# A change to a kernel

A Trainium2 kernel in raw Bass. Each change is traced through the code before it is run; then its result is given, and at the end why.

## The inputs

From the reference program:

~~~python
D_MODEL = 1024
BATCH = 1
SEQ = 512
DEPTH = 2
N_EVEN = (DEPTH + 1) // 2
N_ODD = DEPTH // 2
M_WIDTH = D_MODEL // 2
M_HEADS = 4
M_HEAD_DIM = M_WIDTH // M_HEADS
M_CONV = 4
QKV_BLOCK = 4
M_CHUNK = 64
S_WIDTH = D_MODEL // 2
S_GROUP = 16
S_GROUPS = S_WIDTH // S_GROUP
S_STATE = 64
DT_MIN = 1e-3
DT_MAX = 1e-1
IN_EVEN = 2 * M_WIDTH + S_WIDTH
MIX_EVEN = M_WIDTH + S_WIDTH
H_EXPAND = 128
H_HEADS = D_MODEL // H_EXPAND
H_WIDTH = H_HEADS * H_EXPAND
H_CHUNK = 64
IN_ODD = 4 * H_WIDTH
D_FF = -(-8 * D_MODEL // (3 * 256)) * 256
EPS = 1e-6
GRID_W = 64
CHUNK = 128
Q_BLOCK = 128
N_HEADS = 8
N_KV_HEADS = 2
HEAD_DIM = 64
GQA_GROUP = N_HEADS // N_KV_HEADS
ATTN_WIDTH = N_HEADS * HEAD_DIM
KV_WIDTH = N_KV_HEADS * HEAD_DIM
SG_HEADS = 8
SG_HEAD_DIM = 64
SG_WIDTH = SG_HEADS * SG_HEAD_DIM
MIX_WIDTH = ATTN_WIDTH + SG_WIDTH
IN_WIDTH = ATTN_WIDTH + 2 * KV_WIDTH + 2 * SG_WIDTH
D_FF_2 = 2816
CONV_W = 3
ROPE_THETA = 10000.0
_drawn_inputs = setup_inputs
def setup_inputs(seed=0):
    out = dict(first_inputs(seed))
    for name, value in second_inputs(seed + 1).items():
        if name != "x":
            out[name + "_2"] = value
    return out
def setup_inputs(seed=0):
    import zlib
    import numpy as np
    out = dict(_drawn_inputs(seed))
    spreads = {}
    factors = {'ab_conv_b': 3.871,
     'ab_a_re': 8.0,
     'ab_b_glu': 8.0,
     'c_lb_raw': 7.497,
     'q_norm_g_2': 7.096,
     'k_norm_g_2': 7.112,
     'sg_norm_g_2': 6.507,
     'sg_b_2': 3.343,
     'conv_b_2': 5.971}
    for name, (base, spread) in spreads.items():
        noise = np.random.default_rng([zlib.crc32(name.encode()), seed]).standard_normal(out[name].shape)
        drawn = base * np.exp(spread * noise) if base else spread * noise
        out[name] = __import__('jax').numpy.asarray(drawn.astype(out[name].dtype))
    for name, factor in factors.items():
        out[name] = (out[name] * factor).astype(out[name].dtype)
    return out
~~~

## The kernel

This version passes the check below. Parts that the changes do not touch are left out, as marked.

~~~python
from contextlib import ExitStack, contextmanager
import numpy as np
import concourse.bass as bass
from concourse import mybir
F32 = mybir.dt.float32
F32R = mybir.dt.float32r
ALU = mybir.AluOpType
ACT = mybir.ActivationFunctionType
AX = mybir.AxisListType
P = 128
SEQ = 512
D = 1024
KD = D // P
TT = SEQ // P
D_FF = 2816
KF = D_FF // P
EPS = 1e-6
# ... lines 18 to 25 left out
M_HEADS = 4
# ... lines 27 to 31 left out
HEAD = 64
# ... lines 33 to 81 left out
class Count:
    def __init__(self):
        self.seen, self.shift = {}, {}
    def __call__(self, sem, by=1):
        self.seen[sem.name] = self.seen.get(sem.name, 0) + by
        return self.now(sem)
    def now(self, sem):
        value = self.seen.get(sem.name, 0)
        return value if sem.name not in self.shift else self.shift[sem.name] + value
    @contextmanager
    def loop(self, eng, times, per):
        before = dict(self.seen)
        with eng.Fori(0, times) as i:
            self.shift = {sem.name: i * by for sem, by in per}
# ... lines 96 to 98 left out
        want = {sem.name: by for sem, by in per}
# ... lines 100 to 102 left out
def program(nc, a, upto):
    ctx = ExitStack()
    with ctx:
# ... lines 106 to 113 left out
        def sem(name):
            return ctx.enter_context(nc.semaphore(name))
# ... lines 116 to 128 left out
        shifted, ident, ones = lead[:, 0:2 * P], lead[:, P:2 * P], lead[:, 2 * P:3 * P]
# ... lines 130 to 137 left out
        eps = place("eps", [P, 1])
        sq_sum = place("sq_sum", [P, SEQ])
        dev = place("dev", [P, TT])
        inv = place("inv", [P, TT])
        warm = place("warm", [P, 1])
        tmp = place("tmp", [P, 4, SEQ])
        small = place("small", [P, 256])
        lstm_w4 = place("lstm_w4", [P, 3, 4, 4])
# ... lines 146 to 148 left out
        def m(name, shape, kb, dt=F32):
            assert M0 + 1024 * kb + 4 * int(np.prod(shape[1:])) <= M1, name
            return place(name, shape, dt, at=M0 + int(1024 * kb))
# ... lines 152 to 163 left out
        xm = m("xm", [P, 4, SEQ], 0)
# ... lines 165 to 177 left out
        s5_k = sq_sum[:].rearrange("p (g w) -> p g w", g=GROUPS)
# ... lines 179 to 181 left out
        s5_ldt = small[:, 152:152 + GROUPS]
# ... lines 183 to 185 left out
        s5_state = hm("s5_state", [P, GROUPS, CH], 8)
        s5_w = hm("s5_w", [P, GROUPS, CH], 16)
        s5_z = hm("s5_z", [P, GROUPS, CH], 24)
        ys_step = hm("ys_step", [P, GROUPS, CH], 16)
        ys = m("ys", [P, 4, SEQ], 64)
# ... lines 191 to 198 stand in the diff
        km = m("km", [P, 4, SEQ], 72)
# ... lines 200 to 208 stand in the diff
        gc = m("gc", [P, 8, SEQ], 0)
        mix_hi = m("mix_hi", [P, 8, SEQ], 32, F32R)
        mix_lo = m("mix_lo", [P, 8, SEQ], 48, F32R)
        c_k = m("c_k", [P, SEQ], 64)
        c_f = m("c_f", [P, SEQ], 66)
# ... lines 214 to 243 left out
        head_dev = small[:, 64:64 + 40]
        gate_dev = small[:, 104:104 + 32]
        top_score = small[:, 136:140]
        shift = small[:, 140:144]
        total = small[:, 144:148]
        share = small[:, 148:152]
        bank = [ctx.enter_context(nc.psum_tensor(f"bank{b}", [P, 512], F32)) for b in range(8)]
        us_dram = nc.dram_tensor("us_dram", [4 * P, STEP, CH], F32, kind="Internal").ap()
        ys_dram = nc.dram_tensor("ys_dram", [4 * P, STEP, CH], F32, kind="Internal").ap()
        bank_free = [sem(f"bank{b}_free") for b in range(8)]
        raw_full = [sem(f"raw{s}_full") for s in range(RING)]
        hi_done = sem("hi_done")
        lo_done = sem("lo_done")
        slab_done = sem("slab_done")
        lead_in, x_in, early_in, rows_in, rows_in_fast = (sem(k) for k in ("lead_in", "x_in", "early_in", "rows_in", "rows_in_fast"))
        s5_in_sem, lstm_in = sem("s5_in"), sem("lstm_in")
        x_turned, x_ready = sem("x_turned"), sem("x_ready")
        par_turned, par_ready = sem("par_turned"), sem("par_ready")
        eps_ready = sem("eps_ready")
        sq_ready, sum_ready, stat_ready, std_ready = (sem(k) for k in ("sq_ready", "sum_ready", "stat_ready", "std_ready"))
        inv_ready, scale_ready, pool_step = sem("inv_ready"), sem("scale_ready"), sem("pool_step")
        h_ready, hid_ready, evac_ready = sem("h_ready"), sem("hid_ready"), sem("evac_ready")
        act_for_dve, dve_for_act = sem("ffn_scalar_to_vector"), sem("ffn_vector_to_scalar")
        vector_step = sem("vector_step")
        scalar_step = sem("scalar_step")
        def five(name):
            return {k: sem(f"{name}_{k}") for k in ("pe_to_vector", "pe_to_scalar", "vector_to_pe",
                                                     "scalar_to_pe", "vector_to_scalar", "scalar_to_vector")}
        prep, s5, lstm, hgrn = five("prep"), five("s5"), five("lstm"), five("hgrn")
        qk_squared, qk_summed, qk_rooted, qk_inverted, qk_spread, qk_normal, qk_partner, k_turned, q_turned = (
            sem(f"qk_{k}") for k in ("squared", "summed", "rooted", "inverted", "spread", "normal", "partner", "k", "q"))
        k_swapped, v_in, v_turned, v_copied = (sem(k) for k in ("k_swapped", "v_in", "v_turned", "v_copied"))
        vv_in, sgw_turned, sgw_copied, vv_turned, vv_copied, vv_summed, vv_rooted, vv_normal, gate_mixed, gated_ready = (
            sem(k) for k in ("vv_in", "sgw_turned", "sgw_copied", "vv_turned", "vv_copied", "vv_summed", "vv_rooted",
# ... lines 278 to 285 stand in the diff
        def cols(w):
            return w.rearrange("(k p) n -> p k n", p=P)
        SIZE = {"ab_in": 12, "ab_glu": 4, "ab_out": 8, "ffn1": 44, "ffn2": 24, "c_in": 32, "c_out": 8,
                "s_in": 14, "s_out": 8, "up": 44, "down": 24}
        parts = [["ab_in", "ab_glu", "ab_out"], ["ffn1", "ffn2"], ["c_in", "c_out"], ["ffn1", "ffn2"],
# ... lines 291 to 295 left out
        def col(name, i=0):
            c = ROWS[name] + i
            return par[:, c:c + 1]
# ... lines 299 to 460 left out
        def _(pe):
            n = Count()
            at = {"slab": 0, "bank": 0}
            def take(b):
                pe.wait_ge(bank_free[b], n(bank_free[b]))
                return bank[b]
# ... lines 467 to 545 left out
            for b in range(ROW_BLOCKS):
                out = take(4 + b % 4)
                r = block_rows(b)
                nc.tensor.transpose(out[:, 0:r], rows[0:r, b], ident[0:r, 0:r]).then_inc(par_turned, 1)
            def project():
# ... lines 551 to 553 left out
                for v in range(2):
# ... lines 555 to 557 left out
                    mm.then_inc(prep["pe_to_vector"], 1)
                product(h_hi, h_lo, [KD], 4)
                pe.wait_ge(prep["vector_to_pe"], n(prep["vector_to_pe"]))
                for i in range(GROUPS // 4):
# ... lines 562 to 565 left out
                    mm.then_inc(prep["pe_to_scalar"], 1)
                pe.wait_ge(prep["vector_to_pe"], n(prep["vector_to_pe"]))
# ... lines 568 to 571 left out
                mm.then_inc(prep["pe_to_scalar"], 1)
                product(h_hi, h_lo, [KD], 2)
                pe.wait_ge(prep["scalar_to_pe"], n(prep["scalar_to_pe"]))
                for j in range(STEP):
                    out = take(5 + j % 3)
                    off = P - GW * (STEP - 1 - j)
                    nc.tensor.matmul(out[:], shifted[:, off:off + P], s5_k.rearrange("p g w -> p (g w)"),
                                     start=True, stop=True).then_inc(prep["pe_to_scalar"], 1)
                product(h_hi, h_lo, [KD], 2)
            def s5_core():
                pe.wait_ge(us_loaded, 16 * STEP)
                for i in range(4):
# ... lines 584 to 587 left out
                    mm.then_inc(s5["pe_to_scalar"], 1)
                for i in range(4):
                    out = take(i)
                    pe.wait_ge(s5["scalar_to_pe"], n(s5["scalar_to_pe"]))
                    nc.tensor.matmul(out[:], swap, s5_state[:, 8 * i:8 * i + 8].rearrange("p g c -> p (g c)"),
                                     start=True, stop=True).then_inc(s5["pe_to_vector"], 1)
                pe.wait_ge(s5["vector_to_pe"], n(s5["vector_to_pe"]))
                for i in range(4):
                    out = take(4 + i)
                    nc.tensor.matmul(out[:], swap, s5_z[:, 8 * i:8 * i + 8].rearrange("p g c -> p (g c)"),
                                     start=True, stop=True).then_inc(s5["pe_to_vector"], 1)
                for i in range(4):
                    out = take(i)
                    pe.wait_ge(s5["vector_to_pe"], n(s5["vector_to_pe"]))
# ... lines 602 to 607 left out
                    mm.then_inc(s5["pe_to_scalar"], 1)
            def lstm_front():
                pe.wait_ge(lstm["vector_to_pe"], n(lstm["vector_to_pe"]))
                for k in range(4):
                    pe.wait_ge(lstm["scalar_to_pe"], n(lstm["scalar_to_pe"]))
                    for v, src in ((0, xc), (1, xc), (2, xm)):
                        out = take(4 + v)
                        nc.tensor.matmul(out[:], lstm_bd[:, v, k], src[:, k], start=True, stop=True)\
# ... lines 616 to 622 stand in the diff
                for v in range(2):
                    out = take(4 + v)
                    for j in range(12):
                        mm = nc.tensor.matmul(out[0:M_HEADS, :], lstm_wif[:, j, 4 * v:4 * v + 4], (qm, km, vf)[j // 4][:, j % 4],
                                              start=(j == 0), stop=(j == 11))
                    mm.then_inc(lstm["pe_to_scalar"], 1)
            def lstm_heads():
                pe.wait_ge(lstm["vector_to_pe"], n(lstm["vector_to_pe"]))
                out = take(6)
                for t in range(TT):
                    mm = nc.tensor.transpose(out[:, 4 * t:4 * t + 4], rowv[:, 7, t * P:(t + 1) * P], ident[0:4, 0:4])
                mm.then_inc(lstm["pe_to_vector"], 1)
                pe.wait_ge(lstm["scalar_to_pe"], n(lstm["scalar_to_pe"]))
                out = take(7)
                for t in range(TT):
                    mm = nc.tensor.transpose(out[:, 4 * t:4 * t + 4], rowv[:, 5, t * P:(t + 1) * P], ident[0:4, 0:4])
                mm.then_inc(lstm["pe_to_vector"], 1)
                def scores(h):
                    out = take(4)
                    nc.tensor.matmul(out[:], pick[:, h], rowv[:, 3], start=True, stop=True).then_inc(top_out, 1)
                    for t in range(TT):
# ... lines 644 to 661 stand in the diff
                                                  start=(s == 0), stop=(s == t))
                    mm.then_inc(lstm["pe_to_vector"], 1)
# ... lines 664 to 684 stand in the diff
                s5_core()
                lstm_front()
                pe.wait_ge(h_ready, n(h_ready, 4))
                product(h_hi, h_lo, [4], 4)
                lstm_heads()
# ... lines 690 to 700 left out
            def c():
                def weigh():
                    out = take(4)
                    pe.wait_ge(hgrn["scalar_to_pe"], n(hgrn["scalar_to_pe"]))
                    for t in range(TT):
                        mm = nc.tensor.transpose(out[:, t * P:(t + 1) * P], c_i[:, t * P:(t + 1) * P], ident)
                    mm.then_inc(hgrn["pe_to_scalar"], 1)
                    out = take(5)
                    pe.wait_ge(hgrn["vector_to_pe"], n(hgrn["vector_to_pe"]))
                    for t in range(TT):
                        mm = nc.tensor.transpose(out[:, t * P:(t + 1) * P], c_k[:, t * P:(t + 1) * P], ident)
                    mm.then_inc(hgrn["pe_to_scalar"], 1)
# ... lines 713 to 716 left out
                    mm.then_inc(hgrn["pe_to_vector"], 1)
                def update():
# ... lines 719 to 724 left out
                    mm.then_inc(hgrn["pe_to_vector"], 1)
                def read():
                    out = take(5)
                    pe.wait_ge(hgrn["vector_to_pe"], n(hgrn["vector_to_pe"], 2))
# ... lines 729 to 734 left out
                    mm.then_inc(hgrn["pe_to_scalar"], 1)
                def square():
                    out = take(6)
                    pe.wait_ge(hgrn["scalar_to_pe"], n(hgrn["scalar_to_pe"]))
                    nc.tensor.matmul(out[:], ones, c_o[:], start=True, stop=True).then_inc(hgrn["pe_to_scalar"], 1)
# ... lines 740 to 859 left out
            for t in range(TT):
                for v in range(2):
                    out = take(4 + (2 * t + v) % 4)
                    for k in range(4):
                        mm = nc.tensor.transpose(out[:, k * P:(k + 1) * P], x[:, 4 * v + k, t * P:(t + 1) * P], ident)
                    mm.then_inc(out_turned, 1)
        @block.scalar
        def _(act):
# ... lines 868 to 891 left out
                at["bank"] += 1
                return (at["bank"] - 1) % RING
            def squares(src, dst, wait=None):
                for k in range(src.shape[1]):
                    if wait is not None:
# ... lines 897 to 903 stand in the diff
                    .then_inc(std_ready, 1)
            def leave(y, sq, slabs):
                first = at["bank"]
                load_root()
                def body(i):
                    for t in range(RING):
# ... lines 910 to 913 left out
                        nc.scalar.activation(sq[:, k], bank[b][:].unsqueeze(1), ACT.Square).then_inc(sq_ready, 1)
# ... lines 915 to 918 left out
            def project():
                v = [s5_v[:, i] for i in range(16)]
                act.wait_ge(s5_in_sem, 16 * 9)
                nc.scalar.activation(v[0], s5_ldt, ACT.Exp).then_inc(prep["scalar_to_vector"], 1)
                act.wait_ge(prep["vector_to_scalar"], n(prep["vector_to_scalar"]))
                nc.scalar.activation(v[7], v[1], ACT.Exp)
                nc.scalar.activation(s5_r8[:], v[1], ACT.Exp, scale=float(STEP))
                nc.scalar.activation(v[8], v[4], ACT.Sin)
                nc.scalar.activation(v[9], v[5], ACT.Sin).then_inc(prep["scalar_to_vector"], 1)
                for t in range(8):
                    slab()
                    b = turned_bank()
                    if t < 4:
                        nc.scalar.activation(xm[:, t], bank[b][:], ACT.Copy).then_inc(bank_free[b], 1)
                    else:
                        nc.scalar.activation(zs[:, t - 4], bank[b][:], ACT.Silu).then_inc(bank_free[b], 1)
                for i in range(GROUPS // 4):
                    act.wait_ge(prep["pe_to_scalar"], n(prep["pe_to_scalar"]))
                    nc.scalar.activation(s5_in[:, 4 * i:4 * i + 4], bank[4 + i % 4][:].rearrange("p (g w) -> p g w", g=4),
                                         ACT.Copy).then_inc(bank_free[4 + i % 4], 1)
                act.wait_ge(prep["pe_to_scalar"], n(prep["pe_to_scalar"]))
                nc.scalar.activation(s5_k, bank[4][:].rearrange("p (g w) -> p g w", g=GROUPS), ACT.Copy)\
                    .then_inc(prep["scalar_to_pe"], 1)
                act.drain().then_inc(bank_free[4], 1)
                act.drain().then_inc(prep["scalar_to_vector"], 1)
                slab()
                slab()
                for j in range(STEP):
                    act.wait_ge(prep["pe_to_scalar"], n(prep["pe_to_scalar"]))
                    nc.scalar.activation(s5_conv[:, :, j], bank[5 + j % 3][:].rearrange("p (g w) -> p g w", g=GROUPS),
                                         ACT.Copy).then_inc(bank_free[5 + j % 3], 1)
                act.wait_ge(prep["vector_to_scalar"], n(prep["vector_to_scalar"]))
# ... lines 951 to 956 left out
                act.drain().then_inc(us_ready, 1)
                act.wait_ge(hgrn["vector_to_scalar"], n(hgrn["vector_to_scalar"]))
                nc.scalar.activation(small[:, 0:16], small[:, 0:16], ACT.Exp).then_inc(hgrn["scalar_to_vector"], 1)
            def convolved():
                for k in range(4):
                    act.wait_ge(lstm["vector_to_scalar"], n(lstm["vector_to_scalar"]))
                    nc.scalar.activation(xc[:, k], xc[:, k], ACT.Silu).then_inc(lstm["scalar_to_pe"], 1)
            def s5_core():
                for i in range(4):
                    act.wait_ge(s5["pe_to_scalar"], n(s5["pe_to_scalar"]))
                    nc.scalar.activation(s5_state[:, 8 * i:8 * i + 8], bank[4 + i][:].rearrange("p (g c) -> p g c", g=8),
                                         ACT.Copy).then_inc(s5["scalar_to_pe"], 1)
                for i in range(4):
                    act.wait_ge(s5["pe_to_scalar"], n(s5["pe_to_scalar"]))
                    nc.scalar.activation(ys_step[:, 8 * i:8 * i + 8], bank[i][:].rearrange("p (g c) -> p g c", g=8),
                                         ACT.Copy).then_inc(bank_free[i], 1)
                act.drain().then_inc(ys_ready, 1)
            def s5_gelu():
                act.wait_ge(s5["vector_to_scalar"], n(s5["vector_to_scalar"]))
                nc.scalar.activation(ys[:], ys[:], ACT.Gelu_apprx_tanh).then_inc(s5["scalar_to_vector"], 1)
            def s5_glu():
                for t in range(4):
                    slab()
                    nc.scalar.activation(gate[:, t], bank[turned_bank()][:], ACT.Sigmoid, bias=col("b_glu", t))\
                        .then_inc(s5["scalar_to_vector"], 1)
            def lstm_projections():
                for k in range(4):
                    for v, (dst, scale) in enumerate(((qm, 1.0), (km, float(P) ** -0.5), (vf, 1.0), (vt, 1.0))):
                        act.wait_ge(lstm["pe_to_scalar"], n(lstm["pe_to_scalar"]))
                        to = dst[:, k] if v < 3 else dst[:, k].rearrange("p t w -> p (t w)")
                        nc.scalar.activation(to, bank[4 + v][:], ACT.Copy, scale=scale).then_inc(bank_free[4 + v], 1)
                act.drain().then_inc(lstm["scalar_to_pe"], 1)
            def lstm_gates():
                act.wait_ge(lstm["pe_to_scalar"], n(lstm["pe_to_scalar"], 2))
                i_b, f_b = lstm_bif[:, 0:1], lstm_bif[:, 1:2]
                r = [rowv[:, j] for j in range(8)]
                nc.scalar.activation(r[2], bank[5][0:M_HEADS, :], ACT.Abs, bias=f_b).then_inc(scalar_step, 1)
                nc.scalar.activation(r[1], bank[5][0:M_HEADS, :], ACT.Identity, bias=f_b).then_inc(bank_free[5], 1)
                nc.scalar.activation(r[0], bank[4][0:M_HEADS, :], ACT.Identity, bias=i_b).then_inc(bank_free[4], 1)
                act.wait_ge(scalar_step, n(scalar_step))
                nc.scalar.activation(r[3], r[2], ACT.Exp, scale=-1.0).then_inc(scalar_step, 1)
                act.wait_ge(scalar_step, n(scalar_step))
                nc.scalar.activation(r[4], r[3], ACT.Ln, bias=1.0).then_inc(lstm["scalar_to_vector"], 1)
            def lstm_heads():
                act.wait_ge(lstm["vector_to_scalar"], n(lstm["vector_to_scalar"]))
                nc.scalar.activation(rowv[:, 5], rowv[:, 4], ACT.Exp, scale=-1.0).then_inc(lstm["scalar_to_pe"], 1)
                def weights(h):
                    act.wait_ge(top_out, n(top_out))
                    nc.scalar.activation(neg_top[:], bank[4][:], ACT.Copy).then_inc(top_in, 1)
                    for t in range(TT):
                        act.wait_ge(expo_ready, n(expo_ready))
# ... lines 1008 to 1022 stand in the diff
                convolved()
                s5_core()
                lstm_projections()
                s5_gelu()
                lstm_gates()
                s5_glu()
# ... lines 1029 to 1042 left out
            def c():
# ... lines 1044 to 1051 left out
                def turn(gemm, mixer):
                    if gemm:
                        sigmoid(0)
                    if mixer:
                        act.wait_ge(hgrn["pe_to_scalar"], n(hgrn["pe_to_scalar"]))
                        nc.scalar.activation(c_it[:].rearrange("p t w -> p (t w)"), bank[4][:], ACT.Copy).then_inc(bank_free[4], 1)
                        act.wait_ge(hgrn["pe_to_scalar"], n(hgrn["pe_to_scalar"]))
                        nc.scalar.activation(c_kt[:].rearrange("p t w -> p (t w)"), bank[5][:], ACT.Copy).then_inc(bank_free[5], 1)
                        act.drain().then_inc(hgrn["scalar_to_pe"], 1)
# ... lines 1061 to 1063 left out
                    if mixer:
                        act.wait_ge(hgrn["pe_to_scalar"], n(hgrn["pe_to_scalar"]))
                        nc.scalar.activation(c_o[:], bank[5][:], ACT.Square).then_inc(hgrn["scalar_to_pe"], 1)
                    if gemm:
                        act.wait_ge(hgrn["vector_to_scalar"], n(hgrn["vector_to_scalar"]))
                        nc.scalar.activation(c_f[:], c_f[:], ACT.Ln).then_inc(hgrn["scalar_to_vector"], 1)
                        act.wait_ge(hgrn["vector_to_scalar"], n(hgrn["vector_to_scalar"]))
                        nc.scalar.activation(c_e[:], c_b[:], ACT.Exp)
                        nc.scalar.activation(tmp[:, 0], c_d[:], ACT.Exp)
                        nc.scalar.activation(tmp[:, 1], c_d[:], ACT.Exp, scale=-1.0).then_inc(hgrn["scalar_to_vector"], 1)
                        slab()
                        nc.scalar.activation(c_i[:], bank_of[3][:], ACT.Copy).then_inc(free[3], 1)
                        act.drain().then_inc(hgrn["scalar_to_pe"], 1)
                    if mixer:
                        act.wait_ge(hgrn["pe_to_scalar"], n(hgrn["pe_to_scalar"]))
# ... lines 1079 to 1089 left out
            def gated(i):
# ... lines 1091 to 1093 left out
                for t in IN_ORDER:
# ... lines 1095 to 1100 left out
                    if t < 5:
                        nc.scalar.activation(qk_sq[:, t], bank[b][:], ACT.Square).then_inc(qk_squared, 1)
                        nc.scalar.activation(qa[:, t], bank[b][:], ACT.Copy).then_inc(bank_free[b], 1)
                    elif t == 5:
                        nc.scalar.activation(va[:], bank[b][:], ACT.Copy).then_inc(bank_free[b], 1)
                        act.drain().then_inc(v_in, 1)
# ... lines 1107 to 1109 left out
                    if t == 13:
                        act.drain().then_inc(vv_in, 1)
                        act.wait_ge(v_turned, n(v_turned))
                        nc.scalar.activation(v_tok[:].rearrange("p t w -> p (t w)"), bank[5][:], ACT.Copy).then_inc(bank_free[5], 1)
                        act.drain().then_inc(v_copied, 1)
# ... lines 1115 to 1118 left out
                        act.drain().then_inc(sgw_copied, 1)
                    if t == 6:
# ... lines 1121 to 1123 left out
                        act.drain().then_inc(vv_copied, 1)
                act.wait_ge(vv_summed, n(vv_summed))
                nc.scalar.activation(gate_dev, gate_dev, ACT.Sqrt, bias=eps[:, 0:1], scale=1.0 / HEAD).then_inc(vv_rooted, 1)
                def exps(u):
                    act.wait_ge(max_ready, n(max_ready))
                    nc.scalar.activation(prob[:, u % 4], bank[2 + u % 3][:], ACT.Exp, bias=shift[:, u % 4:u % 4 + 1],
                                         scale=HEAD ** -0.5, accum_out=total[:, u % 4:u % 4 + 1]).then_inc(exp_ready, 1)
                def head_out(j):
                    act.wait_ge(head_done, n(head_done, 2))
                    nc.scalar.activation(oa_sq[:, j], bank[j % 2][:], ACT.Square).then_inc(sq_ready, 1)
# ... lines 1134 to 1169 left out
            def conv_ffn(i):
# ... lines 1171 to 1173 left out
                def body(j):
                    for p in range(2):
                        for v in range(2):
                            slab()
                            k = j * 2 + (p + v * KF + base)
                            nc.scalar.activation(tmp[:, 2 * p + v], bank[(first + 2 * p + v) % RING][:], ACT.Identity,
                                                 scale=col_at("up_conv", k + 2 * KF), bias=col_at("up_conv", k + 6 * KF))\
# ... lines 1181 to 1207 left out
        def _(dve):
# ... lines 1209 to 1227 left out
            def step(ins):
                ins.then_inc(vector_step, 1)
                n(vector_step)
            def settle(s=vector_step):
                dve.wait_ge(s, n.now(s))
            def own(ins, s):
                ins.then_inc(s, 1)
                n(s)
            def flag(s):
                dve.drain().then_inc(s, 1)
            def tt(out, x0, x1, op):
                step(nc.vector.tensor_tensor(out, x0, x1, op))
            def ts(out, x0, s1, s2, op0, op1):
                if op1 is None:
                    step(nc.vector.tensor_scalar(out, x0, s1, None, op0))
                else:
                    step(nc.vector.tensor_scalar(out, x0, s1, s2, op0, op1))
            def stt(out, x0, sc, x1, op0, op1):
                step(nc.vector.scalar_tensor_tensor(out, x0, sc, x1, op0, op1))
# ... lines 1247 to 1287 left out
            def s5_prepare():
# ... lines 1289 to 1314 left out
                nc.vector.tensor_scalar(v[5], v[5], PI_IN, -PI_IN, ALU.min, ALU.max).then_inc(prep["vector_to_scalar"], 1)
# ... lines 1316 to 1390 left out
                for j in range(2):
                    dve.wait_ge(prep["pe_to_vector"], n(prep["pe_to_vector"]))
# ... lines 1393 to 1445 left out
            def convolve():
                for k in range(4):
                    ts(xc[:, k], xm[:, k], col("conv_w", 12 + k), col("conv_b", k), ALU.mult, ALU.add)
                settle()
                for j in (1, 2, 3):
                    for k in range(4):
                        stt(xc[:, k, j:SEQ], xm[:, k, 0:SEQ - j], col("conv_w", 4 * (3 - j) + k), xc[:, k, j:SEQ],
# ... lines 1453 to 1456 left out
                for k in range(4):
                    flag(lstm["vector_to_scalar"])
            def s5_core():
                def flat(t, i):
                    return t[:, 8 * i:8 * i + 8].rearrange("p g c -> p (g c)")
                for i in range(4):
                    dve.wait_ge(s5["pe_to_vector"], n(s5["pe_to_vector"]))
# ... lines 1464 to 1470 left out
                for g in range(GROUPS):
                    step(nc.vector.tensor_tensor_scan(s5_z[:, g], s5_r8[:, g:g + 1].to_broadcast([P, CH]), s5_w[:, g], 0.0,
                                                      ALU.mult, ALU.add))
                settle()
                flag(s5["vector_to_pe"])
                for i in range(4):
                    dve.wait_ge(s5["pe_to_vector"], n(s5["pe_to_vector"]))
# ... lines 1478 to 1481 left out
                    nc.vector.tensor_tensor(flat(s5_state, i), flat(s5_state, i), flat(s5_w, i), ALU.subtract)\
                        .then_inc(s5["vector_to_pe"], 1)
            def lay_out():
                dve.wait_ge(lstm_in, 16 * 6)
                for v in range(3):
# ... lines 1487 to 1493 stand in the diff
                    step(nc.vector.scalar_tensor_tensor(ys[:, k], us[:, k].rearrange("p i c -> p (i c)"), col("s5_d", k),
                                                        ys[:, k], ALU.mult, ALU.add))
                settle()
                flag(s5["vector_to_scalar"])
                dve.wait_ge(s5["scalar_to_vector"], n(s5["scalar_to_vector"]))
# ... lines 1499 to 1509 left out
            def lstm_gates():
                r = [rowv[:, j] for j in range(8)]
                dve.wait_ge(lstm["scalar_to_vector"], n(lstm["scalar_to_vector"]))
                stt(r[5], r[1], 0.0, r[4], ALU.min, ALU.subtract)
                settle()
                step(nc.vector.tensor_tensor_scan(r[6], ones[0:M_HEADS, 0:1].to_broadcast([M_HEADS, SEQ]), r[5], 0.0,
                                                  ALU.mult, ALU.add))
                settle()
                tt(r[7], r[0], r[6], ALU.subtract)
                settle()
                step(nc.vector.tensor_tensor_scan(r[2], r[7], r[7], 0.0, ALU.max, ALU.max))
                settle()
# ... lines 1522 to 1528 stand in the diff
                    dve.wait_ge(lstm["pe_to_vector"], n(lstm["pe_to_vector"]))
                    step(nc.vector.tensor_copy(columns, bank[b][:, 0:16].rearrange("p (s h) -> p s h", s=TT)))
                    flag(bank_free[b])
                settle()
                def exponents(h):
                    dve.wait_ge(top_in, n(top_in))
                    flag(bank_free[4])
                    for t in range(TT):
                        own(nc.vector.tensor_scalar(lstm_t[:, t, t * P:SEQ], neg_top[:, t * P:SEQ], g_col[:, t, h:h + 1], 0.0,
                                                    ALU.add, ALU.min), expo_ready)
                def weigh(h):
                    for t in range(TT):
                        dve.wait_ge(scored, n(scored))
                        dve.wait_ge(weight_ready, n(weight_ready))
                        tt(sc_m[:, t, t * P:SEQ], bank[6 + t % 2][:, 0:SEQ - t * P], lstm_t[:, t, t * P:SEQ], ALU.mult)
                        settle()
                        flag(bank_free[6 + t % 2])
                        own(nc.vector.tensor_tensor(sc_m[:, t, t * P:(t + 1) * P], sc_m[:, t, t * P:(t + 1) * P], causal, ALU.mult),
# ... lines 1547 to 1598 stand in the diff
                    parts_of_h([lstm_v[:, 3]], h)
            def lower_bounds():
                e, w = small[:, 0:16], small[:, 16:32]
                r0, r1 = (par[:, ROWS["lb_raw"] + 8 * j:ROWS["lb_raw"] + 8 * j + 8] for j in range(2))
                tt(w[:, 0:8], r0, r1, ALU.max)
                settle()
# ... lines 1605 to 1607 left out
                flag(hgrn["vector_to_scalar"])
# ... lines 1609 to 1611 left out
                step(nc.vector.reciprocal(w[:, 8:16], w[:, 0:8]))
# ... lines 1613 to 1620 left out
                ts(lb[:, 1], lb[:, 0], -1.0, 1.0, ALU.mult, ALU.add)
                ts(lb[:, 2], lb[:, 0], 1.0, None, ALU.subtract, None)
# ... lines 1623 to 1661 left out
            def c():
# ... lines 1663 to 1669 left out
                def turn(gemm, mixer):
# ... lines 1671 to 1678 left out
                    if mixer is not None:
                        dve.wait_ge(hgrn["pe_to_vector"], n(hgrn["pe_to_vector"]))
# ... lines 1681 to 1685 left out
                    if mixer is not None:
                        dve.wait_ge(hgrn["pe_to_vector"], n(hgrn["pe_to_vector"]))
# ... lines 1688 to 1695 left out
                    if gemm is not None:
                        dve.wait_ge(hgrn["scalar_to_vector"], n(hgrn["scalar_to_vector"]))
                        ts(c_k[:].unsqueeze(1), c_sig[:, 1:2], less, kept, ALU.mult, ALU.add)
                        nc.vector.tensor_scalar(c_f[:].unsqueeze(1), c_sig[:, 1:2], kept, low, ALU.mult, ALU.add)\
                            .then_inc(hgrn["vector_to_scalar"], 1)
# ... lines 1701 to 1847 left out
            def conv_ffn(i):
# ... lines 1849 to 1851 left out
                def body(j):
                    for p in range(2):
                        only_split(2)
                        for v in range(2):
# ... lines 1856 to 1861 left out
                            ins = nc.vector.scalar_tensor_tensor(c_[:, 0:SEQ - 1], bank[b][:, 1:SEQ],
# ... lines 1863 to 1929 left out
~~~

## The check

Each version is built for the chip and then run in the instruction-level simulator with its race detector on. The run must end, and the outputs must be finite and agree with the reference within bounds. A version can fail by a data race, a semaphore race, a deadlock, NaN or inf, wrong values, a read of memory that it has not written, or a refusal by the build. The simulator fills memory that was never written with NaN and refuses most reads of bytes that still belong to an earlier tile.

## Change 1, to the kernel above

~~~diff
--- before.py
+++ after.py
@@ -191,8 +191,8 @@
         gate = hm("gate", [P, 4, SEQ], 8)
         gated_ys = m("gated_ys", [P, 4, SEQ], 16)
         xc = tmp
-        lstm_bd = m("lstm_bd", [P, 3, 4, P], 24)
-        neg_top = m("neg_top", [P, SEQ], 30)
+        lstm_bd = m("lstm_bd", [P, 4, 4, P], 24)
+        neg_top = sq_sum
         qm = m("qm", [P, 4, SEQ], 32)
         vt = m("vt", [P, 4, TT, P], 40)
         rowv = m("rowv", [M_HEADS, 8, SEQ], 48)
@@ -200,9 +200,9 @@
         vf = m("vf", [P, 4, SEQ], 80)
         lstm_v = m("lstm_v", [P, 4, SEQ], 0)
         sc_m = m("sc_m", [P, TT, SEQ], 16)
-        lstm_b = m("lstm_b", [P, 3, SEQ], 64)
+        num_sq = m("num_sq", [P, SEQ], 64)
         g_col, low_col = (small[:, 16 * v:16 * v + 16].rearrange("p (s h) -> p s h", s=TT) for v in range(2))
-        den_col, var_col, root_col, root_t = (small[:, 32 + TT * v:32 + TT * v + TT] for v in range(4))
+        den_col, var_col, dev_col, scale_col, value_mean = (small[:, 32 + TT * v:32 + TT * v + TT] for v in range(5))
         lstm_t = m("lstm_t", [P, 4, SEQ], 80)
         c_q = m("c_q", [P, SEQ], 16)
         c_sig = m("c_sig", [P, 3, SEQ], 18)
@@ -278,8 +278,8 @@
                              "vv_normal", "gate_mixed", "gated_ready"))
         score_ready, max_ready, exp_ready, prob_ready, prob_turned, prob_copied, head_done = (
             sem(k) for k in ("score_ready", "max_ready", "exp_ready", "prob_ready", "prob_turned", "prob_copied", "head_done"))
-        top_out, top_in, expo_ready, weight_ready, scored, weighed, level_ready = (
-            sem(f"lstm_{k}") for k in ("top_out", "top_in", "exponent", "weight", "scored", "weighed", "level"))
+        top_out, top_in, expo_ready, weight_ready, scored, weighed, head_scaled = (
+            sem(f"lstm_{k}") for k in ("top_out", "top_in", "exponent", "weight", "scored", "weighed", "scaled"))
         us_stored, us_loaded, ys_stored, ys_loaded = (sem(k) for k in ("us_stored", "us_loaded", "ys_stored", "ys_loaded"))
         late_in, us_ready, ys_ready = sem("late_in"), sem("us_ready"), sem("ys_ready")
         out_turned, out_ready, out_stored = sem("out_turned"), sem("out_ready"), sem("out_stored")
@@ -616,7 +616,7 @@
                             .then_inc(lstm["pe_to_scalar"], 1)
                     out = take(7)
                     for t in range(TT):
-                        mm = nc.tensor.matmul(out[:, t * P:(t + 1) * P], xm[:, k, t * P:(t + 1) * P], lstm_bd[:, 2, k],
+                        mm = nc.tensor.matmul(out[:, t * P:(t + 1) * P], xm[:, k, t * P:(t + 1) * P], lstm_bd[:, 3, k],
                                               start=True, stop=True)
                     mm.then_inc(lstm["pe_to_scalar"], 1)
                 pe.wait_ge(lstm["scalar_to_pe"], n(lstm["scalar_to_pe"]))
@@ -644,18 +644,12 @@
                         out = take(6 + t % 2)
                         nc.tensor.matmul(out[:, 0:SEQ - t * P], km[:, h, t * P:(t + 1) * P], qm[:, h, t * P:SEQ],
                                          start=True, stop=True).then_inc(scored, 1)
-                def spread(column, ready):
-                    out = take(5)
-                    pe.wait_ge(ready, n(ready))
-                    for t in range(TT):
-                        mm = nc.tensor.matmul(out[:, t * P:(t + 1) * P], column[:, t:t + 1].to_broadcast([P, P]), ident,
-                                              start=True, stop=True)
-                    mm.then_inc(lstm["pe_to_vector"], 1)
                 def sums_over(h):
-                    num, den = take(0), take(1)
+                    num, den = take(2 * (h % 2)), take(2 * (h % 2) + 1)
                     for t in range(TT):
                         pe.wait_ge(weighed, n(weighed))
-                        nc.tensor.matmul(num[:, t * P:SEQ], vt[:, h, t], sc_m[:, t, t * P:SEQ], start=(t == 0), stop=(t == 3))
+                        mm = nc.tensor.matmul(num[:, t * P:SEQ], vt[:, h, t], sc_m[:, t, t * P:SEQ], start=(t == 0), stop=(t == 3))
+                    mm.then_inc(lstm["pe_to_scalar"], 1)
                     for t in range(TT):
                         for s in range(t + 1):
                             mm = nc.tensor.matmul(den[:, t:t + 1], sc_m[:, s, t * P:(t + 1) * P], ones[:, 0:1],
@@ -664,21 +658,22 @@
                 scores(0)
                 sums_over(0)
                 for h in range(M_HEADS):
-                    more = h + 1 < M_HEADS
-                    if more:
+                    if h + 1 < M_HEADS:
                         scores(h + 1)
-                    spread(den_col, lstm["vector_to_pe"])
-                    out = take(2)
-                    pe.wait_ge(lstm["vector_to_pe"], n(lstm["vector_to_pe"]))
-                    nc.tensor.matmul(out[:], ones, lstm_b[:, 0], start=True, stop=True).then_inc(lstm["pe_to_vector"], 1)
-                    if more:
-                        sums_over(h + 1)
-                    out = take(3)
+                    out = bank[2 * (h % 2) + 1]
                     pe.wait_ge(lstm["scalar_to_pe"], n(lstm["scalar_to_pe"]))
                     for t in range(TT):
-                        mm = nc.tensor.matmul(out[:, t:t + 1], lstm_b[:, 2, t * P:(t + 1) * P], ones[:, 0:1], start=True, stop=True)
-                    mm.then_inc(lstm["pe_to_scalar"], 1)
-                    spread(root_col, level_ready)
+                        mm = nc.tensor.matmul(out[:, TT + t:TT + t + 1], num_sq[:, t * P:(t + 1) * P], ones[:, 0:1],
+                                              start=True, stop=True)
+                    mm.then_inc(lstm["pe_to_vector"], 1)
+                    if h + 1 < M_HEADS:
+                        sums_over(h + 1)
+                    out = take(5)
+                    pe.wait_ge(head_scaled, n(head_scaled))
+                    for t in range(TT):
+                        mm = nc.tensor.matmul(out[:, t * P:(t + 1) * P], scale_col[:, t:t + 1].to_broadcast([P, P]), ident,
+                                              start=True, stop=True)
+                    mm.then_inc(lstm["pe_to_vector"], 1)
             def ab():
                 sums(sq_ab, KD)
                 project()
@@ -897,7 +892,7 @@
                         act.wait_ge(wait, n(wait))
                     nc.scalar.activation(dst[:, k], src[:, k], ACT.Square).then_inc(sq_ready, 1)
             def load_root():
-                nc.scalar.activation(warm[:], eps[:], ACT.Sqrt)
+                return nc.scalar.activation(warm[:], eps[:], ACT.Sqrt)
             def deviation(width):
                 act.wait_ge(stat_ready, n(stat_ready))
                 nc.scalar.activation(dev[:], bank[4][:, 0:TT], ACT.Sqrt, bias=eps[:, 0:1], scale=1.0 / width)\
@@ -1008,15 +1003,14 @@
                         nc.scalar.activation(lstm_t[:, t, t * P:SEQ], lstm_t[:, t, t * P:SEQ], ACT.Exp).then_inc(weight_ready, 1)
                 weights(0)
                 for h in range(M_HEADS):
+                    act.wait_ge(lstm["pe_to_scalar"], n(lstm["pe_to_scalar"]))
+                    nc.scalar.activation(num_sq[:], bank[2 * (h % 2)][:], ACT.Square).then_inc(lstm["scalar_to_pe"], 1)
                     if h + 1 < M_HEADS:
                         weights(h + 1)
+                    load_root().then_inc(scalar_step, 1)
+                    act.wait_ge(scalar_step, n(scalar_step))
                     act.wait_ge(lstm["vector_to_scalar"], n(lstm["vector_to_scalar"]))
-                    nc.scalar.activation(lstm_b[:, 2], lstm_b[:, 1], ACT.Square).then_inc(lstm["scalar_to_pe"], 1)
-                    act.wait_ge(lstm["pe_to_scalar"], n(lstm["pe_to_scalar"]))
-                    nc.scalar.activation(root_t, bank[3][:, 0:TT], ACT.Ln, bias=eps[:, 0:1], scale=1.0 / P)\
-                        .then_inc(scalar_step, 1)
-                    act.wait_ge(scalar_step, n(scalar_step))
-                    nc.scalar.activation(root_col, root_t, ACT.Exp, scale=-0.5).then_inc(lstm["scalar_to_vector"], 1)
+                    nc.scalar.activation(dev_col, var_col, ACT.Sqrt, bias=eps[:, 0:1]).then_inc(lstm["scalar_to_vector"], 1)
             def ab():
                 deviation(D)
                 project()
@@ -1487,7 +1481,13 @@
                     tt(lstm_bd[:, v].rearrange("p t (n e) -> p t n e", e=4),
                        lstm_w4[:, v].unsqueeze(2).to_broadcast([P, 4, 32, 4]),
                        quad.unsqueeze(1).unsqueeze(3).to_broadcast([P, 4, 32, 4]), ALU.mult)
-                own(dve.drain(), lstm["vector_to_pe"])
+                step(nc.vector.tensor_reduce(value_mean, lstm_w4[:, 2], AX.X, ALU.add))
+                settle()
+                ts(value_mean, value_mean, -1.0 / P, None, ALU.mult, None)
+                settle()
+                for k in range(4):
+                    ts(lstm_bd[:, 3, k], lstm_bd[:, 2, k], value_mean[:, k:k + 1], None, ALU.add, None)
+                flag(lstm["vector_to_pe"])
             def s5_gelu():
                 dve.wait_ge(ys_loaded, 16)
                 for k in range(4):
@@ -1522,7 +1522,7 @@
                 ts(r[3], r[2], -1.0, None, ALU.mult, None)
                 tt(r[4], r[6], r[2], ALU.add)
                 settle()
-                own(dve.drain(), lstm["vector_to_pe"])
+                flag(lstm["vector_to_pe"])
                 flag(lstm["vector_to_scalar"])
             def lstm_heads():
                 for b, columns in ((6, g_col), (7, low_col)):
@@ -1547,52 +1547,45 @@
                             weighed)
                     settle(weighed)
                 def denominators(h):
+                    den = bank[2 * (h % 2) + 1][:, 0:TT]
                     dve.wait_ge(lstm["pe_to_vector"], n(lstm["pe_to_vector"]))
-                    stt(den_col, bank[1][:, 0:TT], -1.0, low_col[:, :, h], ALU.mult, ALU.max)
-                    settle()
-                    tt(den_col, bank[1][:, 0:TT], den_col, ALU.max)
-                    flag(bank_free[1])
-                    settle()
-                    own(nc.vector.reciprocal(den_col, den_col), lstm["vector_to_pe"])
-                hv, centred = lstm_b[:, 0], lstm_b[:, 1]
+                    stt(den_col, den, -1.0, low_col[:, :, h], ALU.mult, ALU.max)
+                    settle()
+                    tt(den_col, den, den_col, ALU.max)
+                    settle()
+                    step(nc.vector.reciprocal(den_col, den_col))
+                    settle()
+                def scale(h):
+                    den = bank[2 * (h % 2) + 1]
+                    dve.wait_ge(lstm["pe_to_vector"], n(lstm["pe_to_vector"]))
+                    stt(var_col, den[:, TT:2 * TT], 1.0 / P, den_col, ALU.mult, ALU.mult)
+                    flag(bank_free[2 * (h % 2) + 1])
+                    settle()
+                    tt(var_col, var_col, den_col, ALU.mult)
+                    flag(lstm["vector_to_scalar"])
+                    dve.wait_ge(lstm["scalar_to_vector"], n(lstm["scalar_to_vector"]))
+                    step(nc.vector.reciprocal(scale_col, dev_col))
+                    settle()
+                    own(nc.vector.tensor_tensor(scale_col, scale_col, den_col, ALU.mult), head_scaled)
+                    settle(head_scaled)
                 exponents(0)
                 parts_of_h([gated_ys[:, t] for t in range(4)], 4)
                 weigh(0)
                 denominators(0)
                 for h in range(M_HEADS):
-                    more = h + 1 < M_HEADS
-                    if more:
+                    if h + 1 < M_HEADS:
                         exponents(h + 1)
                         weigh(h + 1)
-                    ts(lstm_v[:, 0], xc[:, h], col("skip", h), None, ALU.mult, None)
+                    ts(lstm_v[:, 0], bank[2 * (h % 2)][:], col("mh_gain", h), None, ALU.mult, None)
+                    flag(bank_free[2 * (h % 2)])
+                    scale(h)
+                    if h + 1 < M_HEADS:
+                        denominators(h + 1)
                     dve.wait_ge(lstm["pe_to_vector"], n(lstm["pe_to_vector"]))
-                    step(nc.vector.tensor_copy(lstm_v[:, 1], bank[5][:]))
+                    tt(lstm_v[:, 1], lstm_v[:, 0], bank[5][:], ALU.mult)
                     flag(bank_free[5])
                     settle()
-                    own(nc.vector.tensor_tensor(hv, bank[0][:], lstm_v[:, 1], ALU.mult), lstm["vector_to_pe"])
-                    flag(bank_free[0])
-                    settle(lstm["vector_to_pe"])
-                    dve.wait_ge(lstm["pe_to_vector"], n(lstm["pe_to_vector"]))
-                    stt(centred, bank[2][:], -1.0 / P, hv, ALU.mult, ALU.add)
-                    flag(lstm["vector_to_scalar"])
-                    flag(bank_free[2])
-                    if more:
-                        denominators(h + 1)
-                    dve.wait_ge(lstm["scalar_to_vector"], n(lstm["scalar_to_vector"]))
-                    ts(var_col, bank[3][:, 0:TT], 1.0 / P, EPS, ALU.mult, ALU.add)
-                    flag(bank_free[3])
-                    tt(root_t, root_col, root_col, ALU.mult)
-                    settle()
-                    tt(root_t, root_t, var_col, ALU.mult)
-                    settle()
-                    ts(root_t, root_t, -0.5, 1.5, ALU.mult, ALU.add)
-                    settle()
-                    own(nc.vector.tensor_tensor(root_col, root_col, root_t, ALU.mult), level_ready)
-                    dve.wait_ge(lstm["pe_to_vector"], n(lstm["pe_to_vector"]))
-                    stt(lstm_v[:, 2], centred, col("mh_gain", h), bank[5][:], ALU.mult, ALU.mult)
-                    flag(bank_free[5])
-                    settle()
-                    tt(lstm_v[:, 2], lstm_v[:, 2], lstm_v[:, 0], ALU.add)
+                    stt(lstm_v[:, 2], xc[:, h], col("skip", h), lstm_v[:, 1], ALU.mult, ALU.add)
                     settle()
                     tt(lstm_v[:, 3], lstm_v[:, 2], zs[:, h], ALU.mult)
                     settle()
~~~

### Trace

1. Hunks in order.
 - Placement: `lstm_bd` grows from three to four planes at 24; `neg_top` becomes `sq_sum`.
 - `lstm_b` at 64 becomes `num_sq` [P, SEQ]; the `small` columns 32.. become five groups of four.
 - Semaphores: `level_ready` becomes `head_scaled`.
 - PE `lstm_front`: `vt` uses plane 3.
 - PE heads: `spread` is removed; `sums_over` takes banks 0,1 or 2,3 by parity and increments `pe_to_scalar` after the numerator; the variance matmul writes columns 4 to 7 of the denominator's bank without a take; the spread of `scale_col` goes to bank 5.
 - ACT: `load_root` returns its instruction; the loop squares the numerator bank and later takes a Sqrt of `var_col`.
 - DVE: `lay_out` builds `value_mean` and plane 3; `lstm_gates` uses `flag`; `denominators`, the new `scale` and the head loop are rewritten.

2. Space. `lstm_bd` is 4·4·128·4 = 8192 bytes, 24 to 32 KiB, ending where `qm` starts. `num_sq` occupies 64 to 66, inside the old `lstm_b`. `value_mean` is `small[:, 48:52]`, below `head_dev` at 64. Whether another early buffer still needs 30 to 32 KiB when `lay_out` runs lies in left-out lines.

3. Is `sq_sum` still in use when `neg_top` is written? Its alias `s5_k` is read by PE in `project`. ACT writes `neg_top` only after `act.wait_ge(top_out, ...)`, a much later matmul; PE matmuls complete in program order. The shape [P, SEQ] also fits `neg_top[:, t * P:SEQ]`. Clear.

4. Arithmetic. `lstm_w4[:, 2]` reduced over X gives, per input channel and head, the sum of its four outputs; times -1/128 this is minus the mean over the 128 outputs. Adding it to every column of `lstm_bd[:, 2, k]` centres the value per head. The gates still use plane 2 through `vf`. The numerator is then centred, so var = sum(num²)/128·(1/den)², eps is added inside Sqrt, and `scale_col` = 1/den/dev. Multiplying by `mh_gain` and adding `xc`·skip agrees with the old formula. Each DVE operation has one PSUM input at most. The `settle()` calls stand between plane 2, `value_mean` and plane 3, and `flag` drains before PE is released.

5. Counts. `own(dve.drain(), lstm["vector_to_pe"])` counted on DVE as well; the later `settle(lstm["vector_to_pe"])` is gone, so `flag` suffices. PE waits on it once in `lstm_front` and once in `lstm_heads`: two flags, two waits. On `pe_to_vector`, PE's order is den(0), var(0), den(1), spread(0), var(1), den(2), spread(1), and so on; DVE waits in `denominators(0)`, `scale(0)`, `denominators(1)`, spread(0), `scale(1)`. They match through var(3), spread(3).

6. Deadlock? At h=0 PE runs `scores(1)`, whose third take needs bank 6 freed by `weigh(1)` t=0. That needs `weights(1)`, which ACT reaches after squaring num(0), already done. Then var(0), `sums_over(1)` on banks 2,3, and spread(0) after `scale(0)`. At h=1 `sums_over(2)` takes banks 0 and 1, freed at DVE h=0 by the `lstm_v[:, 0]` line and by `scale(0)`. h=3 has no scores or sums. No cycle appears.

7. Reuse of small buffers. `num_sq` is rewritten by ACT for h+1 after `pe_to_scalar` of `sums_over(h+1)`, issued behind var(h) on PE: ordered. `scale_col` is rewritten in `scale(h+1)` after DVE waited for spread(h). `den_col` is rewritten by `denominators(h+1)` after `settle(head_scaled)`. `var_col` is rewritten after ACT's `scalar_to_vector`. The old `ys` bytes under `num_sq` are consumed by DVE before the `weighed` increments that release the first numerator, as far as the printed order shows.

8. Is PE's variance matmul ordered after DVE's reads of the denominator in the same bank? DVE reads `bank[2 * (h % 2) + 1][:, 0:TT]` in `stt` and `tt` of `denominators(h)`. PE writes columns 4 to 7 there after only `pe.wait_ge(lstm["scalar_to_pe"], ...)`. The old code used separate banks with takes. For h=0, `scores(1)` stands before the variance matmul; its third take of bank 6 needs `weigh(1)` t=0, which follows `denominators(0)` on DVE. So h=0 is ordered. For h=1, `scores(2)` needs `weigh(2)`, after `denominators(1)`; h=2 is the same through `scores(3)`.

9. The last trip, h=3, has no scores. `denominators(3)` runs at DVE h=2, after `scale(2)` has incremented `head_scaled`. PE at h=2 passes `head_scaled`, does spread(2) into bank 5 (free since h=1), enters h=3 and waits for `scalar_to_pe`. ACT gives that after `num_sq` of head 3: it needs num(3), finished in `sums_over(3)`, and its own Sqrt of head 2, which DVE consumed before `head_scaled`. Nothing in this chain waits for `denominators(3)`. DVE's two reads of bank 3, columns 0 to 3, and PE's write of bank 3, columns 4 to 7, are unordered. All 128 partitions are written, so the quadrants coincide. The Trainium skill's PSUM page says that two engines on one bank and quadrant collide even at disjoint columns. `start=True` leaves the denominator data intact, so the fault is the conflict, not the values.

10. How near in time? After `head_scaled` DVE does two four-element operations, while PE does four 128-column matmuls and then the variance ones. The reads will probably finish first in a run, so a detector that only sees actual overlap could miss this; one that follows ordering would not.

11. A second place: at h=3 ACT's Square and DVE's `ts(lstm_v[:, 0], bank[2 * (h % 2)][:], ...)` both read bank 2. For h<3 `weight_ready` from `weights(h+1)` orders them; at h=3 no `weigh` follows. This is read against read, and DVE arrives after the tail of head 2. The early `bank_free[2]` does not let PE overwrite, since PE then waits for `scalar_to_pe`.

12. The new WAW on `warm` is closed by `act.wait_ge(scalar_step, n(scalar_step))`. The Sqrt input is a sum of squares plus eps, so no NaN arises.

13. Weighing: values, counts and space hold on the printed lines. The gaps are bank 3 at the last head, variance write against denominator read, and the bank 2 reads behind it. The forecast is a PSUM bank conflict reported as a race, with doubt because the columns are disjoint and the timing is likely benign.

Verdict before the run: it fails with a data race (chance of passing: 38 in 100).

### Result

The version failed with a data race.

~~~text
PsumBankConflict: PSUM bank conflict (core 0): DVE READ(bank3) and the earlier PE WRITE(bank3) both use PSUM bank 3, partitions 0-31, and nothing orders them: the earlier instruction is PE instruction #733 and engine DVE is only synchronized with PE instructions through #725.
Prior Instruction I-2246 :  PE Matmult out=[dt.float32@bank3_set+7:[[512, 128], [1, 1]]] in=[dt.float32@lead_58_set+256:[[384, 128], [1, 1]], dt.float32@num_sq_114_set+384:[[512, 128], [1, 128]]] start_tensor_calc=True stop_tensor_calc=True tile_size=(128, 128) tile_position=(0, 0)  update:S[lstm_pe_to_vector]++1
Current Instruction I-10475 : DVE TensorScalarPtr wait:S[lstm_pe_to_vector]>=11 out=[dt.float32@small_66_set+32:[[256, 128], [1, 4]]] in=[dt.float32@bank3_set:[[512, 128], [1, 4]], -1, dt.float32@small_66_set+19:[[256, 128], [4, 4]]] op0=AluOpType.mult reverse0=False op1=AluOpType.max reverse1=False apply_transpose=False is_tensor_scalar_addr=False is_scalar_tensor_tensor=True is_tensor_tensor_scan=False negate_second_output=False  update:S[vector_step]++1
~~~

## Trying a fix

Step 9 found this fault. Wait `lstm_pe_to_vector` 11 is that of `denominators(3)`, reading `bank3`; PE #733 is the last variance matmul of head 3, and #725 ends that head's denominator. PE needs a wait counting those reads. Step 11's bank 2 reads need ordering too.

~~~diff
--- before.py
+++ after.py
@@ -662,4 +662,5 @@
                         scores(h + 1)
                     out = bank[2 * (h % 2) + 1]
+                    pe.wait_ge(lstm["vector_to_pe"], n(lstm["vector_to_pe"]))
                     pe.wait_ge(lstm["scalar_to_pe"], n(lstm["scalar_to_pe"]))
                     for t in range(TT):
@@ -1553,4 +1554,5 @@
                     settle()
                     tt(den_col, den, den_col, ALU.max)
+                    flag(lstm["vector_to_pe"])
                     settle()
                     step(nc.vector.reciprocal(den_col, den_col))
@@ -1577,7 +1579,8 @@
                         exponents(h + 1)
                         weigh(h + 1)
+                    scale(h)
                     ts(lstm_v[:, 0], bank[2 * (h % 2)][:], col("mh_gain", h), None, ALU.mult, None)
                     flag(bank_free[2 * (h % 2)])
-                    scale(h)
+                    settle()
                     if h + 1 < M_HEADS:
                         denominators(h + 1)
~~~

Four drained flags match four PE waits, each after both denominator reads and before the variance write. DVE reaches each flag without needing that write, so no cycle arises. Moving `scale(h)` first puts the numerator read behind ACT's Square through `scalar_to_pe` and `pe_to_vector`; the bank is next taken after the following variance. The risks are another use of `vector_to_pe` in left-out lines and a later fault that the first stop hid. Chance of passing: 86 in 100.

The patched version passed the check.

The run confirms that the wait in PE's head loop and the `flag` in `denominators` close the `bank3` fault without a deadlock or a semaphore race; the patched version was not run on a chip. This cures the fault and keeps the shared bank. On the first three trips `scores(h + 1)` already gave the order, so there the wait adds none. The numerator read can no longer go ahead of `scale(h)`. No run tested that hunk alone.

## Why change 1 failed

The rule is on the Trainium skill's PSUM page: two engines on one bank and quadrant collide even at disjoint columns. The hardware does not arbitrate: by that page, accesses that overlap in time raise `PSUM_COLLISION` and can return wrong data. Before the change the denominator had bank 1 and the variance bank 3, each behind a take and a `flag(bank_free[...])`.

The trace in hindsight. The forecast was right. Step 9 decided it.

Step 8's "third take of bank 6" is false: `scores` takes bank 6 twice (t=0 and t=2), and the second take needs `weigh` t=0. Its conclusion holds. Step 6's "third take" is off in the same way: `scores` takes bank 4 first, then 6, 7 and 6, so the take that needs `weigh(1)` t=0 is the fourth. Step 10's "reads will probably finish first in a run" is contradicted: the message names the PE write as the earlier instruction.

The doubt about whether the checker would report disjoint columns is settled. Step 11's unordered bank 2 reads were not named by the message. In the patched version the numerator is read after `scale(h)`, whose variance wait orders that read behind ACT's Square. Step 2 left the 30 to 32 KiB bytes to unseen lines.

To carry over. When two results come to share a PSUM bank and a take is dropped, check on every trip, above all the last one that skips a block, that a wait orders the other engine's accesses to that bank and quadrant, reads and writes alike, against the new write.
